# A change to a kernel

A Trainium2 kernel in Tile. Each change is traced through the code before it is run; then its result is given, and at the end why.

## The inputs

From the reference program:

~~~python
D_MODEL = 1024
BATCH = 1
SEQ = 1024
DEPTH = 2
DEC_BATCH = 8
DEC_SEQ = 8
PAST_LEN = 8192
PAGE_SIZE = 128
N_MIXERS = 2
N_S5_LAYERS = (DEPTH + 1) // 2
N_RWKV_LAYERS = DEPTH // 2
S5_GROUP = 16
S5_GROUPS = D_MODEL // S5_GROUP
S5_STATE = 64
RWKV_HEAD = 64
RWKV_HEADS = D_MODEL // RWKV_HEAD
DECAY_LORA = 64
AAA_LORA = 64
MV_LORA = 32
GATE_LORA = 128
RWKV_GN_EPS = 64e-5
MEM_TOKENS = 256
XA_HEADS = 4
XA_HEAD_DIM = D_MODEL // XA_HEADS
D_FF = 4 * D_MODEL
LN_EPS = 1e-5
DEEPNORM_ALPHA = (2.0 * DEPTH) ** 0.25
DEEPNORM_BETA = (8.0 * DEPTH) ** -0.25
kernel_name = "s5_rwkv7_memxattn_deepnorm_step"
~~~

The reference program's inputs, by name, type and shape:

~~~text
x_prompt: float32 [1, 1024, 1024]
x_sample: float32 [8, 8, 1024]
mem_prompt: float32 [1, 256, 1024]
cache_mem_k: float32 [2, 8, 256, 4, 256]
cache_mem_v: float32 [2, 8, 256, 4, 256]
state_s5_re: float32 [1, 8, 64, 64]
state_s5_im: float32 [1, 8, 64, 64]
state_rwkv: float32 [1, 8, 16, 64, 64]
state_shift: float32 [1, 8, 1024]
ln_g: float32 [2, 3, 1024]
ln_b: float32 [2, 3, 1024]
s5_a_re: float32 [1, 64, 64]
s5_a_im: float32 [1, 64, 64]
s5_log_dt: float32 [1, 64]
s5_b_re: float32 [1, 64, 64, 16]
s5_b_im: float32 [1, 64, 64, 16]
s5_c_re: float32 [1, 64, 16, 64]
s5_c_im: float32 [1, 64, 16, 64]
s5_d: float32 [1, 1024]
s5_w_glu_v: float32 [1, 1024, 1024]
s5_w_glu_g: float32 [1, 1024, 1024]
rwkv_mu: float32 [1, 6, 1024]
rwkv_w_r: float32 [1, 1024, 1024]
rwkv_w_k: float32 [1, 1024, 1024]
rwkv_w_v: float32 [1, 1024, 1024]
rwkv_w_o: float32 [1, 1024, 1024]
rwkv_w0: float32 [1, 1024]
rwkv_w1: float32 [1, 1024, 64]
rwkv_w2: float32 [1, 64, 1024]
rwkv_a0: float32 [1, 1024]
rwkv_a1: float32 [1, 1024, 64]
rwkv_a2: float32 [1, 64, 1024]
rwkv_v0: float32 [0, 1024]
rwkv_v1: float32 [0, 1024, 32]
rwkv_v2: float32 [0, 32, 1024]
rwkv_g1: float32 [1, 1024, 128]
rwkv_g2: float32 [1, 128, 1024]
rwkv_k_k: float32 [1, 1024]
rwkv_k_a: float32 [1, 1024]
rwkv_r_k: float32 [1, 16, 64]
rwkv_lnx_g: float32 [1, 1024]
rwkv_lnx_b: float32 [1, 1024]
xa_w_q: float32 [2, 1024, 1024]
xa_w_k: float32 [2, 1024, 1024]
xa_w_v: float32 [2, 1024, 1024]
xa_w_o: float32 [2, 1024, 1024]
mlp_w1: float32 [2, 1024, 4096]
mlp_w2: float32 [2, 4096, 1024]
~~~

## The kernel

This version passes the check below. Parts that the changes do not touch are left out, as marked.

~~~python
import math
from contextlib import ExitStack
import concourse.bass as bass
import concourse.tile as tile
from concourse import mybir
from concourse.masks import make_identity
F32 = mybir.dt.float32
F32R = mybir.dt.float32r
I32 = mybir.dt.int32
AF = mybir.ActivationFunctionType
ALU = mybir.AluOpType
AX = mybir.AxisListType
PSUM = bass.MemoryType.PSUM
# ... lines 14 to 22 left out
class Parts:
    def __init__(s, t):
        s.t, s.o = t, 0
    def tile(s, shape, dtype, name):
        n = math.prod(shape[1:])
        t = s.t[:, s.o:s.o + n]
        s.o += n
        names = "abcd"[:len(shape) - 1]
        return t.rearrange(f"p ({' '.join(names)}) -> p {' '.join(names)}", **dict(zip(names, shape[1:])))
    def seek(s, o):
        s.o = o
class Net:
    def __init__(s, nc, tc, I, O):
        s.nc, s.tc, s.I, s.O = nc, tc, I, O
# ... lines 37 to 39 left out
    def mul(s, e, out, a, b):
        e.tensor_tensor(out=out, in0=a, in1=b, op=ALU.mult)
    def add(s, e, out, a, b):
        e.tensor_tensor(out=out, in0=a, in1=b, op=ALU.add)
    def sub(s, e, out, a, b):
        e.tensor_tensor(out=out, in0=a, in1=b, op=ALU.subtract)
    def mm(s, out, lhsT, rhs, start=True, stop=True, **k):
        s.lastmm = s.t.matmul(out=out, lhsT=lhsT, rhs=rhs, start=start, stop=stop, **k)
    def mm3(s, ps, wh, wl, xh, xl, first, last):
        s.mm(ps, wh, xh, first, False)
        s.mm(ps, wh, xl, False, False)
        s.mm(ps, wl, xh, False, last)
    def split(s, src, hi, lo, elo=None):
        s.a.copy(out=hi, in_=src)
        s.lastlo = (elo or s.v).tensor_tensor(out=lo, in0=src, in1=hi.bitcast(F32), op=ALU.subtract)
    def wtile(s, src, e=None, cols=1024, rows=128):
        raw = s.raw.tile([128, 1024], F32, name="raw")[:rows, :cols]
        s.load = s.d.dma_start(out=raw, in_=src)
        hi, lo = (s.even(s.wp, 1024, n)[:rows, :cols] for n in ("wh", "wl"))
        s.a.copy(out=hi, in_=raw)
        s.lastlo = (e or s.g).tensor_tensor(out=lo, in0=raw, in1=hi.bitcast(F32), op=ALU.subtract)
# ... lines 61 to 86 left out
    def consts(s, pool):
        nc = s.nc
        s.ident = pool.tile([128, 128], F32, name="ident")
        make_identity(nc, s.ident)
# ... lines 91 to 96 left out
    def cmul(s, pool, orr, oi, ar, ai, br, bi, e=None, nm="c"):
# ... lines 98 to 103 left out
        t1 = view(pool.tile([128, 512], F32, name=nm + "m1", tag=nm + "m1"))
        t2 = view(pool.tile([128, 512], F32, name=nm + "m2", tag=nm + "m2"))
        s.mul(e, t1, ar, br)
        s.mul(e, t2, ai, bi)
        t3 = view(pool.tile([128, 512], F32, name=nm + "m3", tag=nm + "m3"))
        t4 = view(pool.tile([128, 512], F32, name=nm + "m4", tag=nm + "m4"))
        s.mul(e, t3, ar, bi)
        s.mul(e, t4, ai, br)
        s.sub(e, orr, t1, t2)
        s.add(e, oi, t3, t4)
    def rnd(s, out, x, scale):
        v = s.v
        v.tensor_scalar(out=out, in0=x, scalar1=scale, scalar2=None, op0=ALU.mult)
        v.tensor_scalar(out=out, in0=out, scalar1=MAGIC, scalar2=None, op0=ALU.add)
        v.tensor_scalar(out=out, in0=out, scalar1=MAGIC, scalar2=None, op0=ALU.subtract)
    def horner(s, out, r, cs, first):
        s.v.tensor_scalar(out=out, in0=r, scalar1=first, scalar2=None, op0=ALU.mult)
        for c in cs:
            s.v.scalar_tensor_tensor(out=out, in0=out, scalar=c, in1=r, op0=ALU.add, op1=ALU.mult)
    def expx(s, P, out, x):
# ... lines 124 to 130 left out
        v.scalar_tensor_tensor(out=r, in0=k, scalar=-0.693359375, in1=x2, op0=ALU.mult, op1=ALU.add)
        v.scalar_tensor_tensor(out=r, in0=k, scalar=2.12194440e-4, in1=r, op0=ALU.mult, op1=ALU.add)
        s.horner(out, r, [1 / 720, 1 / 120, 1 / 24, 1 / 6, 0.5, 1.0], 1 / 5040)
        v.tensor_scalar(out=out, in0=out, scalar1=1.0, scalar2=None, op0=ALU.add)
        v.tensor_scalar(out=k, in0=k, scalar1=127.0, scalar2=8388608.0, op0=ALU.add, op1=ALU.mult)
        v.tensor_copy(out=ki, in_=k)
        s.mul(v, out, out, ki.bitcast(F32))
    def sincos(s, P, sn, cs, x):
# ... lines 139 to 142 left out
        for c in C2PI:
            v.scalar_tensor_tensor(out=r, in0=k, scalar=-c / 4, in1=src, op0=ALU.mult, op1=ALU.add)
# ... lines 145 to 147 left out
        v.scalar_tensor_tensor(out=ps, in0=ps, scalar=1.0, in1=r, op0=ALU.add, op1=ALU.mult)
# ... lines 149 to 151 left out
        v.scalar_tensor_tensor(out=k, in0=q, scalar=-4.0, in1=k, op0=ALU.mult, op1=ALU.add)
        v.scalar_tensor_tensor(out=q, in0=k, scalar=-1.0, in1=k, op0=ALU.mult, op1=ALU.max)
        kc, ks = r, r2
        v.tensor_scalar(out=kc, in0=q, scalar1=-1.0, scalar2=1.0, op0=ALU.mult, op1=ALU.add)
        v.tensor_scalar(out=ks, in0=q, scalar1=-1.0, scalar2=2.0, op0=ALU.mult, op1=ALU.add)
# ... lines 157 to 162 left out
        s.sub(v, cs, k, q)
    def unit(s, P, c, sn):
# ... lines 165 to 169 left out
        v.tensor_scalar(out=q, in0=q, scalar1=-0.5, scalar2=1.5, op0=ALU.mult, op1=ALU.add)
        s.mul(v, c, c, q)
        s.mul(v, sn, sn, q)
    def s5_setup(s, P, sm):
# ... lines 174 to 176 left out
        def T(nm):
            return (P if nm in ("mag8", "fre", "fim") else sm).tile([128, 64], F32, name=nm)
        dt, x1, ang = T("dt"), T("x1"), T("ang")
        s.expx(sm, dt, ldt)
# ... lines 181 to 183 left out
        s.expx(sm, mag, x1)
# ... lines 185 to 188 left out
        s.sincos(sm, un_s, un_c, ang)
        er, ei = sm.tile([128, 9, 64], F32, name="er"), sm.tile([128, 9, 64], F32, name="ei")
# ... lines 191 to 194 left out
        def bc(t, m, n=64):
            return t.unsqueeze(1).to_broadcast([128, m, n])
        def T2(nm):
            return sm.tile([128, 32], F32, name=nm)
        for m in (1, 2, 4):
            s.cmul(sm, er[:, m + 1:2 * m + 1], ei[:, m + 1:2 * m + 1], er[:, 1:m + 1], ei[:, 1:m + 1],
                   bc(er[:, m], m), bc(ei[:, m], m), g, "p")
        den, t1, nre = T("den"), T("t1_"), T("nre")
        s.fre, s.fim = T("fre"), T("fim")
        s.mul(v, den, lre, lre)
        s.mul(g, t1, lim, lim)
        s.add(v, den, den, t1)
        v.reciprocal(out=den, in_=den)
        g.tensor_scalar(out=nre, in0=er[:, 1], scalar1=-1.0, scalar2=0.0, op0=ALU.add, op1=ALU.add)
        s.mul(g, s.fre, nre, lre)
        s.mul(g, t1, ei[:, 1], lim)
        s.add(g, s.fre, s.fre, t1)
        s.mul(g, s.fre, s.fre, den)
        s.mul(g, s.fim, ei[:, 1], lre)
        s.mul(g, t1, nre, lim)
        s.sub(g, s.fim, s.fim, t1)
        s.mul(g, s.fim, s.fim, den)
# ... lines 217 to 222 left out
        a.copy(out=s.e8, in_=er[:, 8])
        a.activation(out=s.i8[0:64], in_=ei[0:64, 8], func=AF.Copy, scale=-1.0)
        a.copy(out=s.i8[64:128], in_=ei[64:128, 8])
# ... lines 226 to 230 left out
                              in_=src[r].rearrange("p (b h i) -> p b h i", h=2, i=2)[:, :, h])
        for i in range(3):
            c2, s2 = T2(f"uc{i}"), T2(f"us{i}")
            s.cmul(sm, c2, s2, uc, us, uc, us)
            uc, us = c2, s2
        s.unit(sm, uc, us)
        s.loC, s.loS = P.tile([128, 16, 32], F32, name="loC"), P.tile([128, 16, 32], F32, name="loS")
        s.hiC, s.hiS = P.tile([128, 8, 32], F32, name="hiC"), P.tile([128, 8, 32], F32, name="hiS")
        for C, S in ((s.loC, s.loS), (s.hiC, s.hiS)):
            v.memset(C[:, 0], 1.0)
            v.memset(S[:, 0], 0.0)
        v.tensor_copy(out=s.loC[:, 1], in_=uc)
        v.tensor_copy(out=s.loS[:, 1], in_=us)
        def doubled(C, S, n):
            m = 1
            while 2 * m < n:
                lo, hi = m + 1, 2 * m + 1
                s.cmul(sm, C[:, lo:hi], S[:, lo:hi], C[:, 1:m + 1], S[:, 1:m + 1], bc(C[:, m], m, 32), bc(S[:, m], m, 32))
                m *= 2
                if 2 * m >= n and hi < n:
                    c = n - hi
                    s.cmul(sm, C[:, hi:n], S[:, hi:n], C[:, 1:c + 1], S[:, 1:c + 1], bc(C[:, m], c, 32), bc(S[:, m], c, 32))
        doubled(s.loC, s.loS, 16)
# ... lines 254 to 293 stand in the diff
            return x_.unsqueeze(2).to_broadcast([128, 4, n, 16])
        CA = s.uca.tile([128, 4, 9, 16], F32, name="CA")
        m2 = tb().rearrange("p (g t c) -> p g t c", g=4, c=16)
        s.mul(g, CA, ch(cr, 9), tab(s.P1, 9))
        s.mul(g, m2, ch(ci, 9), tab(s.P2, 9))
        s.add(g, CA, CA, m2)
        bx = tb()[:, :512].rearrange("p (g t c) -> p g t c", g=4, c=16)
# ... lines 301 to 320 stand in the diff
        kv = Kd.rearrange("(q c) t -> c q t", q=4)
        for j in range(8):
            s.d.dma_start(out=T[(7 - j) * 16:(8 - j) * 16, :, 16 * j:128], in_=kv[0:16, :, 0:128 - 16 * j])
        def hl(tile_, hi):
            r = tile_[:, :, 2 * b:2 * b + 2].rearrange("p n g -> p g n")
            return (r.unsqueeze(3) if hi else r.unsqueeze(2)).to_broadcast([128, 2, 8, 16])
        def t2():
            return tb()[:, :256].rearrange("p (g h l) -> p g h l", g=2, l=16)
        c2, s2, r1, r2 = t2(), t2(), t2(), t2()
        s.mul(v, c2, hl(s.hiC, 1), hl(s.loC, 0))
        s.mul(g, r1, hl(s.hiS, 1), hl(s.loS, 0))
        s.sub(v, c2, c2, r1)
        s.mul(v, s2, hl(s.hiS, 1), hl(s.loC, 0))
        s.mul(g, r2, hl(s.hiC, 1), hl(s.loS, 0))
        s.add(v, s2, s2, r2)
        C2, S2 = (B.tile([128, 4, 128], F32, name=n) for n in ("C2", "S2"))
        for src, dst in ((c2, C2), (s2, S2)):
            src = src.rearrange("p g h l -> p g (h l)")
            for i in range(2):
                for h in range(2):
                    a.activation(out=dst[64 * h:64 * h + 64, 2 * i:2 * i + 2], in_=src[64 * i:64 * i + 64], func=AF.Copy,
                                 scale=-1.0 if h and dst is S2 else 1.0)
        return U, CA, BM, T, C2, S2
    def s5_batch(s, B, b, U, CA, BM, T, C2, S2):
        v, a, g, t = s.v, s.a, s.g, s.t
        g0 = 4 * b
        G = slice(g0, g0 + 4)
        W = B.tile([128, 4, 128], F32, name="W")
        Vs = B.tile([128, 4, 128], F32, name="Vs")
        v.memset(W[:, :, 0:1], 0.0)
        for h in range(2):
            pv = s.pss(272).rearrange("p (g n) -> p g n", g=2)
            for q in range(2):
                s.mm(pv[:, q], BM[:, 2 * h + q], U[:, 2 * h + q])
            hs = slice(2 * h, 2 * h + 2)
            a.copy(out=Vs[0:64, hs, 1:128], in_=pv[64:128, :, 0:127])
            a.copy(out=Vs[64:128, hs, 1:128], in_=pv[0:64, :, 0:127])
            a.copy(out=s.VL[:, g0 + 2 * h:g0 + 2 * h + 2], in_=pv[:, :, 127:136])
            s.mul(v, W[:, hs, 1:128], C2[:, hs, 1:128], pv[:, :, 0:127])
        s.mul(g, Vs[:, :, 1:128], Vs[:, :, 1:128], S2[:, :, 1:128])
        s.add(v, W[:, :, 1:128], W[:, :, 1:128], Vs[:, :, 1:128])
        Gt = B.tile([128, 4, 128], F32, name="Gt")
        for q in range(4):
            v.tensor_tensor_scan(out=Gt[:, q], data0=s.mag8[:, g0 + q:g0 + q + 1].to_broadcast([128, 128]), data1=W[:, q],
                                 initial=0.0, op0=ALU.mult, op1=ALU.add)
        Gs = Vs
        a.copy(out=Gs[0:64], in_=Gt[64:128])
        a.copy(out=Gs[64:128], in_=Gt[0:64])
        H = B.tile([128, 4, 136], F32, name="H")
# ... lines 370 to 376 stand in the diff
        a = s.a
        Ys = B.tile([128, 4, 136], F32, name="Ys")
        for h in range(2):
            py = s.psg(272).rearrange("p (g n) -> p g n", g=2)
            for q in range(2):
                gg = 2 * h + q
                s.mm(py[:, q], CA[:, gg, 1:9].rearrange("p t c -> p (t c)"), H[:, gg], True, False)
                s.mm(py[:, q], T[:, gg], U[:, gg], False, True)
            a.copy(out=Ys[:, 2 * h:2 * h + 2], in_=py)
        Yd = dr.tile([128, 4, 136], F32, name="Yd")
        s.d.dma_start(out=Yd, in_=Ys)
        return Yd
    def s5_gather(s, B, k, yd, X):
        Y = B.tile([128, 8, 136], F32, name="Yg", bufs=1)
        for h in range(2):
            s.d.dma_start(out=Y[64 * h:64 * h + 64], in_=yd[h].rearrange("(j c) g n -> (c g) j n", c=16))
        z = B.tile([128, TT], F32, name="z", bufs=1)
        s.a.activation(out=z.rearrange("p (n j) -> p n j", j=8), in_=Y.rearrange("p j n -> p n j"),
                       func=AF.Gelu_apprx_tanh)
        s.split(z, X[0][:, k], X[1][:, k], (s.g, s.v)[k % 2])
    def s5_final(s, P):
        v, a, g = s.v, s.a, s.g
        hs = P.tile([128, 64, 9], F32, name="hls")
        a.copy(out=hs[0:64], in_=s.HL[64:128])
        a.copy(out=hs[64:128], in_=s.HL[0:64])
        s.mul(v, s.HL, s.HL, s.e8.unsqueeze(2).to_broadcast([128, 64, 9]))
        s.mul(g, hs, hs, s.i8.unsqueeze(2).to_broadcast([128, 64, 9]))
        s.add(v, s.VL, s.VL, s.HL)
        s.add(v, s.VL, s.VL, hs)
        s.d.dma_start(out=s.O["s5"], in_=s.VL)
    def s5(s, x, X, filler):
# ... lines 408 to 413 stand in the diff
                for _ in range(8):
                    next(filler)
                s.s5_setup(P, sm)
            B = es.enter_context(tc.tile_pool(reuse_waits="tile", name="s5b", bufs=2))
            s.uca = es.enter_context(tc.tile_pool(reuse_waits="tile", name="s5u", bufs=4))
            Tt = [P.tile([128, 4, 128], F32, name=f"T{i}") for i in range(4)]
            for i in range(4):
                s.g.memset(Tt[i], 0.0)
            tabs, todo, yd = {0: s.s5_tables(B, 0, Tt, dr), 1: s.s5_tables(B, 1, Tt, dr)}, {}, []
            for b in range(17):
                if b < 16:
                    todo[b] = s.s5_batch(B, b, *tabs.pop(b))
                if b < 14:
                    tabs[b + 2] = s.s5_tables(B, b + 2, Tt, dr)
                if b:
                    yd.append(s.s5_outputs(B, dr, *todo.pop(b - 1)))
                    if b % 2 == 0:
# ... lines 431 to 436 stand in the diff
        s.d.dma_start(out=m, in_=s.I["mem"])
        todo = None
        def turned(kd, p, st):
            pt = s.psg(256)
            for i in range(2):
                s.t.transpose(pt[:, i * 128:i * 128 + 128], st[:, i * 128:i * 128 + 128], s.ident)
            vt = s.tm(256)
            s.a.copy(out=vt, in_=pt)
            s.d.dma_start(out=kd[:, 512:1024].rearrange("p (m d) -> p m d", m=2)[:, :, (p % 2) * 128:(p % 2) * 128 + 128],
                          in_=vt.rearrange("p (m d) -> p m d", m=2))
        for l in range(2):
            for nm, o in (("wk", "mk"), ("wv", "mv")):
                for p in range(8):
                    w = s.raw.tile([128, 1024], F32, name="raw")
                    s.d.dma_start(out=w, in_=s.I[nm][l, p])
                    ps = s.psg(256)
                    for k in range(8):
                        s.mm(ps, w[:, k * 128:k * 128 + 128], m[:, k], k == 0, k == 7)
                    st = s.tm(256)
                    s.a.copy(out=st, in_=ps)
                    s.d.dma_start(out=s.O[o][l, p], in_=st)
                    kd = kvd[l][p // 2]
                    if todo:
                        turned(*todo)
                        todo = None
                    if nm == "wk":
# ... lines 463 to 465 left out
                    if l == 1 and nm == "wv" and p == 7:
                        turned(*todo)
                    yield
    def residual(s, x, p, q, c, ps, first):
        t0, W = c
        xa = x[:, p:p + q, t0:t0 + W]
        if first:
            s.v.scalar_tensor_tensor(out=xa, in0=xa, scalar=ALPHA, in1=ps, op0=ALU.mult, op1=ALU.add)
# ... lines 474 to 481 left out
    def lndirect(s, x, p, c, ps):
        t0, W = c
        for k in ([p - 1] if p else []) + ([p] if p == 7 else []):
            s.mm(ps, s.ones, x[:, k, t0:t0 + W], k == 0, k == 7)
# ... lines 486 to 494 left out
    def lnsteps(s, x, c, li, acc, X=None, new=None, bank=None, done=None):
# ... lines 496 to 498 left out
        def total(t):
            ps = (bank or s.pss)(W)
            s.mm(ps, s.ones, t[:, 0], True, False)
            s.mm(ps, s.ones, t[:, 1], False, True)
            return ps
        direct = isinstance(acc, tuple)
        mean = (acc[0] if direct else total(acc)).unsqueeze(1).to_broadcast([128, 4, W])
        for h in range(2):
            s.sub(v, xc[h], xc[h], mean)
# ... lines 508 to 510 left out
        for h in range(2):
            for q in range(2):
                xq = xc[h][:, 2 * q:2 * q + 2]
                if direct:
# ... lines 515 to 519 left out
                    for i in range(2):
                        s.mm(var, s.ones, t[:, i], h == q == i == 0, h == q == i == 1)
# ... lines 522 to 533 left out
        rb = rs.unsqueeze(1).to_broadcast([128, 4, W])
        for h in range(2):
            s.mul(v, xc[h], xc[h], rb)
            for k in range(4 * h, 4 * h + 4):
                xk, b, w = x[:, k, t0:t0 + W], s.lng[:, li, 1, k:k + 1], s.lng[:, li, 0, k:k + 1]
                if direct and k > 5:
                    v.tensor_scalar(out=xk, in0=xk, scalar1=w, scalar2=b, op0=ALU.mult, op1=ALU.add)
# ... lines 541 to 544 left out
            if X is not None:
                hs = slice(4 * h, 4 * h + 4)
                s.split(xc[h], X[0][:, hs, t0:t0 + W], X[1][:, hs, t0:t0 + W], g if li < 1 else (v, g)[h])
    def rsqrt(s, var, bias, eps, W, n=128, tables=True):
# ... lines 549 to 552 left out
        else:
            s.v.tensor_scalar(out=t, in0=var, scalar1=eps, scalar2=None, op0=ALU.add)
            s.v.tensor_scalar(out=y.bitcast(I32), in0=t.bitcast(I32), scalar1=-0.5, scalar2=1597463007.0,
                              op0=ALU.mult, op1=ALU.add)
        for _ in range(1 if tables else 3):
            s.v.scalar_tensor_tensor(out=t, in0=var, scalar=eps, in1=y, op0=ALU.add, op1=ALU.mult)
            s.v.scalar_tensor_tensor(out=t, in0=t, scalar=-0.5, in1=y, op0=ALU.mult, op1=ALU.mult)
            s.v.scalar_tensor_tensor(out=y, in0=t, scalar=1.5, in1=y, op0=ALU.add, op1=ALU.mult)
# ... lines 561 to 595 left out
    def softmax(s, B, ps, n):
        v, a = s.v, s.a
        mx = B.tile([128, 2], F32, name="mx")[:, :n]
        v.reduce_max(out=mx, in_=ps, axis=AX.X, negate=True)
        v.tensor_scalar(out=mx, in0=mx, scalar1=0.0625, scalar2=None, op0=ALU.mult)
        sm = B.tile([128, 2], F32, name="sm")[:, :n]
        pr = s.tmj(n, 256)
        for i in range(n):
            a.activation(out=pr[:, i], in_=ps[:, i], func=AF.Exp, bias=mx[:, i:i + 1], scale=0.0625,
                         accum_out=sm[:, i:i + 1])
        v.reciprocal(out=sm, in_=sm)
        for i in range(n):
            v.tensor_scalar(out=pr[:, i], in0=pr[:, i], scalar1=sm[:, i:i + 1], scalar2=None, op0=ALU.mult)
        return pr
    def attention(s, l, x, X, kvd, after, B, B1, early, begin):
        tc, v, a, g = s.tc, s.v, s.a, s.g
        s.lnexp()
        with ExitStack() as es:
            Q = es.enter_context(tc.tile_pool(reuse_waits="tile", name="at", bufs=1))
            qs = Q.tile([128, 2, 8, 32], F32, name="qs")
            g.memset(qs, 0.0)
            def query(h, c, wq):
                t0, W = CH[c]
                qh, ql = s.odd(Q, [128, 2, 256], "qhl")
                for dt, q, ps in s.banks(2, W, s.psq):
# ... lines 621 to 623 left out
                    if c == LAST:
                        a.copy(out=qs[:, dt, :, 0:8], in_=ps[:, 0, 256:320].rearrange("p (b t) -> p b t", t=8))
# ... lines 626 to 634 left out
            def probs(ps):
                pr = s.softmax(B, ps, 2)
                ph, pl = (t[:, :, :256] for t in s.odd(B1, [128, 2, 320], "phl"))
                pt = s.pss().rearrange("p (m t) -> p m t", m=2)
                for m in range(2):
                    for i in range(2):
                        s.t.transpose(pt[:, m, i * 128:i * 128 + 128], pr[:, i, m * 128:m * 128 + 128], s.ident)
                s.split(pt, ph, pl)
                return ph, pl
            def values(h, c, kh, kl, ph, pl, os):
# ... lines 645 to 652 left out
                if c == LAST:
                    ps = s.pss().rearrange("p (d f t) -> p d f t", d=2, f=2)
                    for dt in range(2):
                        for hf in range(2):
                            s.t.transpose(ps[:, dt, hf], os[:, hf, dt * 128:dt * 128 + 128], s.ident)
# ... lines 658 to 661 left out
            def load(nm, h, b):
                t = s.raw.tile([128, 1024], F32, name="raw")
                s.d.dma_start(out=t, in_=s.I[nm][l, h, b // 2])
                return t[:, :512], t[:, 512:]
            def sprobs(h):
                ps = s.psq().rearrange("p (f m) -> p f m", f=2)
                for hf in range(2):
                    for b in range(4):
# ... lines 670 to 672 left out
                        for dt in range(2):
                            s.mm(ps[32 * b:32 * b + 32, hf], qs[:, dt, 4 * hf + b], sk[:, dt * 256:dt * 256 + 256],
                                 dt == 0, dt == 1)
                return s.softmax(B, ps, 2)
            def turned(pr):
                pt = s.psq().rearrange("p (f m t) -> p f m t", f=2, m=2)
                for hf in range(2):
                    for m in range(2):
                        s.t.transpose(pt[:, hf, m], pr[:, hf, m * 128:m * 128 + 128], s.ident)
                pT = B1.tile([128, 2, 2, 128], F32, name="pT")
                a.copy(out=pT, in_=pt)
                return pT
            def svalues(h, pT):
                po = s.pss().rearrange("p (f d) -> p f d", f=2)
                for hf in range(2):
                    for b in range(4):
# ... lines 689 to 691 left out
                        for m in range(2):
                            s.mm(po[32 * b:32 * b + 32, hf], pT[:, hf, m, 32 * b:32 * b + 32], sv[:, m * 256:m * 256 + 256],
                                 m == 0, m == 1)
                os = pT.rearrange("p f m t -> p f (m t)")
                a.copy(out=os, in_=po)
# ... lines 697 to 721 left out
            for u, (h, c) in enumerate(units):
# ... lines 723 to 732 left out
                if u + 1 == len(units):
                    es.close()
# ... lines 735 to 755 left out
    def layer(s, l, x, X, kvd, norm1, norm2):
        tc, v, a, g = s.tc, s.v, s.a, s.g
        NB = 16
        with tc.tile_pool(reuse_waits="tile", name="ab", bufs=2) as B, tc.tile_pool(reuse_waits="tile", name="ab1", bufs=1) as B1, ExitStack() as es:
            M = []
            def combined(P):
                (ta, W), (tb, _) = P
                n = 4 * W
                R = [[X[h].rearrange("p k t -> p (k t)")[:, i * n:i * n + n].rearrange("p (k t) -> p k t", t=W)
                      for h in range(2)] for i in range(7)]
                s.split(x[:, 0:4, ta:ta + W], *R[0], g)
                for h in (0, 2):
                    b11, b21, b12, b22 = (x[:, k + h:k + h + 2, t:t + W] for t in (ta, tb) for k in (0, 4))
                    def part(i, t, e):
                        s.split(t, *(r[:, h:h + 2] for r in R[i]), e)
                    t1, t2 = s.lnt(P[0]), s.lnt(P[0])
                    s.sub(v, t1, b12, b11)
                    s.sub(v, t2, b22, t1)
                    part(3, t1, g)
                    part(4, t2, v)
                    t3, t4 = s.lnt(P[0]), s.lnacc(P[0])
                    s.sub(v, t4, b21, t2)
                    s.sub(v, t3, b22, b12)
# ... lines 779 to 781 left out
                s.split(x[:, 4:8, tb:tb + W], *R[2], g)
                return R
            def panels1(i):
                raw = []
                for j in range(2):
                    raw.append(s.raw.tile([128, 1024], F32, name="raw"))
                    s.d.dma_start(out=raw[j], in_=s.I["w1"][l, 2 * i + j])
                T = [[s.even(s.wp, 1024, n) for n in ("wh", "wl")] for _ in range(3)]
                H = [[[t[:, o:o + 512] for t in T[i]] for o in (0, 512)] for i in range(3)]
                spare = [X[h].rearrange("p k t -> p (k t)")[:, 8080:8592] for h in range(2)]
                a11, a12, a21, a22 = (r[:, o:o + 512] for r in raw for o in (0, 512))
                s.split(raw[0], *T[0], g)
# ... lines 794 to 796 left out
                s.sub(v, s3, a11, a21)
                s.sub(v, s2, s1, a11)
                s.sub(v, s4, a12, s2)
                s.split(raw[0], *T[1], g)
                s.split(raw[1], *T[2], g)
                return H[0][0], H[0][1], H[1][1], spare, H[2][1], H[1][0], H[2][0]
# ... lines 803 to 805 left out
            def hidden(W):
                n = hid[0]
                hid[0] += 1
                P, nm, m = ((M[0], "hhl", 288), (M[0], "hhl", 288), (B1, "phl", 320), (B1, "ohl", 320))[n % 4]
                return [t[:, :, :W] for t in s.odd(P, [128, 2, m], nm)]
            def up(P, w, R):
                W = P[0][1]
                a11, a12, s4, a22, s1, s2, s3 = w
                b11, b21, b22, t1, t2, t3, t4 = R
                def product(ps, wt, r, first=True):
                    for k in range(4):
                        c = slice(k * 128, k * 128 + 128)
                        s.mm(ps, wt[0][:, c], r[0][:, k], first and k == 0, False, skip_group_check=True)
                        s.mm(ps, wt[0][:, c], r[1][:, k], False, False, skip_group_check=True)
                        s.mm(ps, wt[1][:, c], r[0][:, k], False, k == 3, skip_group_check=True)
                pa, pb, pc, pd = s.psq(W), s.psq(W), s.pss(W), s.pss(W)
# ... lines 822 to 829 left out
                a.copy(out=U, in_=pa)
                product(pb, s2, t2)
                s.add(v, U, U, pb)
                product(pc, s3, t3)
                s.add(v, V, U, pc)
                product(pd, s1, t1)
                s.add(v, pb, V, pd)
                product(pa, a12, b21, False)
                square(0, 0, pa)
                square(1, 1, pb)
# ... lines 840 to 869 left out
            def begin():
                M.append(es.enter_context(tc.tile_pool(reuse_waits="tile", name="ml", bufs=2)))
# ... lines 872 to 874 left out
            norm = s.attention(l, x, X, kvd, norm1, B, B1, early, begin)
# ... lines 876 to 879 left out
            def step():
                while norms and next(norms[0], norms) is norms:
# ... lines 882 to 889 left out
            for n, (P, i) in enumerate(todo):
                if n:
                    if i == 0:
                        R = combined(P)
# ... lines 894 to 911 left out
    def rwkv_consts(s, P):
# ... lines 913 to 918 left out
        s.v.tensor_scalar(out=s.rv[:, 5], in0=s.rv[:, 3], scalar1=-1.0, scalar2=1.0, op0=ALU.mult, op1=ALU.add)
        s.v.tensor_scalar(out=s.rv[:, 0:2], in0=s.rv[:, 0:2], scalar1=0.5, scalar2=None, op0=ALU.mult)
# ... lines 921 to 923 left out
    def shifted(s, P, c, x):
# ... lines 925 to 928 left out
        for h, e in ((0, g), (1, v)):
# ... lines 930 to 932 left out
            if c == 0:
                s.sub(e, d[:, :, 1:n], x[:, ks, 0:n - 1], xc[:, :, 1:n])
                e.tensor_scalar(out=d[:, :, 0:1], in0=xc[:, :, 0:1], scalar1=-1.0, scalar2=0.0, op0=ALU.mult, op1=ALU.add)
            else:
                s.sub(e, d[:, :, 0:n], x[:, ks, t0 - 1:t0 + n - 1], xc)
            if c == LAST:
                dl = d[:, :, n:].rearrange("p k (b t) -> p k b t", t=8)
                xs = x[:, ks, NP:].rearrange("p k (b t) -> p k b t", t=8)
                s.sub(g, dl[:, :, :, 1:8], xs[:, :, :, 0:7], xs[:, :, :, 1:8])
                s.sub(g, dl[:, :, :, 0], s.sh[:, ks], xs[:, :, :, 0])
            ds.append(d)
        return ds
    def mixed(s, i, c, x, d):
        t0, W = CH[c]
        for k, q, m in s.banks(8, W, s.tm):
            for e in range(q):
                s.v.scalar_tensor_tensor(out=m[:, e], in0=d[(k + e) // 4][:, (k + e) % 4], scalar=s.mu[:, i, k + e:k + e + 1],
                                         in1=x[:, k + e, t0:t0 + W], op0=ALU.mult, op1=ALU.add)
            yield k, q, m
    def mixes(s, c, x, d, lg, D):
        t0, W = CH[c]
        ps = s.psg(W)
        for k, q, m in s.mixed(5, c, x, d):
            for e in range(q):
                s.mm(ps, lg[:, k + e], m[:, e], k + e == 0, k + e == 7)
        t = s.tm(W)
        s.a.activation(out=t, in_=ps, func=AF.Tanh, scale=0.5)
        s.g.tensor_scalar(out=t, in0=t, scalar1=0.5, scalar2=0.5, op0=ALU.mult, op1=ALU.add)
# ... lines 961 to 981 left out
    def solve(s, v, M, Th, tm, n, load, store):
        with s.tc.issue_after(s.ready[0].ins) if v is s.v else ExitStack():
# ... lines 984 to 987 left out
        for j in range(31):
            m = 31 - j
            tmp = tm[:n, :(j + 1) * m].rearrange("p (c i) -> p c i", i=m)
            s.mul(v, tmp, M[:n, j:j + 1, j + 1:32].to_broadcast([n, j + 1, m]),
                  Th[:n, 0:j + 1, j:j + 1].to_broadcast([n, j + 1, m]))
            s.add(v, Th[:n, 0:j + 1, j + 1:32], Th[:n, 0:j + 1, j + 1:32], tmp)
        store(Th, M)
    def rwkv_r(s, x, X, D):
        tc, v, a, g = s.tc, s.v, s.a, s.g
        E = math.exp(-0.5)
        with ExitStack() as es:
            P = es.enter_context(tc.tile_pool(reuse_waits="tile", name="r1", bufs=1))
# ... lines 1000 to 1003 left out
            for i, m in ((0, 1), (1, 4)):
                r = slice(64 * i, 64 * i + 64)
                s.mul(v, lw[:, 1, :, r], lw[:, 0, :, r], s.mu[:, m].unsqueeze(2).to_broadcast([128, 8, 64]))
# ... lines 1007 to 1009 left out
            raw = s.raw.tile([128, 1024], F32, name="raw")
            s.d.dma_start(out=raw, in_=s.I["wa2"])
            s.split(raw, wah, wal, g)
            hid = s.odd(P, [128, TT], "hid")
            def lora(c, d):
                t0, W = CH[c]
                ps = s.psg(W)
                for k in range(8):
                    s.mm(ps, lw[:, 0, k], x[:, k, t0:t0 + W], k == 0, False)
                for k in range(8):
                    s.mm(ps, lw[:, 1, k], d[k // 4][:, k % 4], False, k == 7)
# ... lines 1021 to 1024 left out
            T = es.enter_context(tc.tile_pool(reuse_waits="tile", name="r1u", bufs=2))
            def unit(p, q, c, ps):
# ... lines 1027 to 1031 left out
                for r, dst, vi in ((slice(0, 64), cs, 0), (slice(64, 128), al, 1)):
# ... lines 1033 to 1038 left out
                    g.tensor_scalar(out=dst, in0=dst, scalar1=0.5, scalar2=0.5, op0=ALU.mult, op1=ALU.add)
                for e in range(q):
                    v.tensor_tensor_scan(out=cs[:, e], data0=scm[:, :W], data1=cs[:, e], initial=0.0,
                                         op0=ALU.mult, op1=ALU.add)
# ... lines 1043 to 1046 left out
                a.copy(out=s.PL[:, p:p + q, 4 * c:4 * c + 4], in_=pc[:, :, 0:4, 63])
                if c == LAST:
                    a.copy(out=s.PL[:, p:p + q, 16:24], in_=pc[:, :, 4].rearrange("p e (c t) -> p e c t", t=8)[:, :, :, 7])
# ... lines 1050 to 1052 left out
            with tc.tile_pool(reuse_waits="tile", name="r1d", bufs=1) as Q:
# ... lines 1054 to 1069 left out
    def rwkv_k(s, x, X, D):
        tc, v, a, g = s.tc, s.v, s.a, s.g
        E = math.exp(-0.5)
        with tc.tile_pool(reuse_waits="tile", name="k1d", bufs=1) as Q, tc.tile_pool(reuse_waits="tile", name="k1u", bufs=2) as T:
# ... lines 1074 to 1080 left out
            def t2(n, q, W, **k):
                return T.tile([128, 512], F32, name=n, **k)[:, :q * W].rearrange("p (e t) -> p e t", e=q)
            def load(p, q, c):
                t0, W = CH[c]
                cs, al = t2("cs", q, W), t2("al", q, W) if p < 2 else x[:, p:p + q, t0:t0 + W]
# ... lines 1086 to 1089 left out
            def unit(p, q, c, ps, cs, al):
                t0, W = CH[c]
                pc = t2("pc", q, W)
# ... lines 1093 to 1097 left out
                k2, y = t2("k2", q, W), t2("y", q, W, bufs=3)
# ... lines 1099 to 1105 left out
                s.mm(pn, bo, k2.rearrange("p e t -> p (e t)"))
# ... lines 1107 to 1111 left out
                v.scalar_tensor_tensor(out=y, in0=n2, scalar=-2.0, in1=y, op0=ALU.add, op1=ALU.mult)
                for e in range(q):
                    v.scalar_tensor_tensor(out=pm[:, e, :, 1:], in0=pc_[:, e, :, 1:], scalar=sc(2, e), in1=pc[:, e, :, 0:63],
                                           op0=ALU.mult, op1=ALU.mult)
                    v.tensor_scalar(out=pm[:, e, :, 0], in0=pc_[:, e, :, 0], scalar1=sc(2, e), scalar2=None, op0=ALU.mult)
# ... lines 1117 to 1129 left out
            def removals(p, q, c, pmt, pm, y, kb):
                t0, W = CH[c]
                dg = Dg[0]
# ... lines 1133 to 1210 left out
    def rwkv_vg(s, x, X, D):
        tc, v, a, g = s.tc, s.v, s.a, s.g
        TL = [(t, min(128, TT - t)) for t in range(0, TT, 128)]
        with tc.tile_pool(reuse_waits="tile", name="v1", bufs=1, side="right") as P:
# ... lines 1215 to 1265 left out
    def rwkv_scan(s, x, D):
        tc, v, a, g = s.tc, s.v, s.a, s.g
        L, U_, R1, R2 = slice(0, 64), slice(64, 128), slice(0, 32), slice(32, 64)
        with tc.tile_pool(reuse_waits="tile", name="r2f", bufs=1) as F, tc.tile_pool(reuse_waits="tile", name="r2", bufs=2) as B, \
# ... lines 1270 to 1281 left out
            def prep(ci, bn=None, own=None):
# ... lines 1283 to 1323 left out
                pb = s.psg(16).rearrange("p (h e) -> p h e", h=2)
# ... lines 1325 to 1374 left out
            def outputs(ci, E, Y):
                R = slice(64 * (ci % 2), 64 * (ci % 2) + 64)
# ... lines 1377 to 1384 left out
                return [s.ps.tile([128, 512], F32, name="py", tag="py", bufs=2).rearrange("p (i t) -> p i t", i=8)
                        for _ in range(2)]
            def finish(k, Y, bn, y=None):
                n = 64 if k == 8 else 128
                R = slice(0, n)
# ... lines 1390 to 1414 left out
            def store(k, y, n):
                R = slice(0, n)
# ... lines 1417 to 1423 left out
            def out(c, p0):
# ... lines 1425 to 1429 left out
                for i in range(2):
                    pi = ps[:, i] if c else get()[:, :w]
                    raw = s.raw.tile([128, 1024], F32, name="raw")
# ... lines 1433 to 1530 left out
            smp = sample(sp.enter_context(tc.tile_pool(reuse_waits="tile", name="r2s", bufs=1)), Parts(x.rearrange("p k t -> p (k t)")))
# ... lines 1532 to 1539 left out
            for ci in range(16):
                E = Es.pop(ci)
                if ci == 2:
                    sp.close()
                    W = es.enter_context(tc.tile_pool(reuse_waits="tile", name="r2w", bufs=1))
# ... lines 1545 to 1591 left out
def build(nc, tc, I, O, upto=None):
    n = Net(nc, tc, I, O)
    with ExitStack() as es:
        def pool(*a, **k):
            return es.enter_context(tc.tile_pool(*a, reuse_waits="tile", **k))
# ... lines 1597 to 1599 left out
        n.ps = ps.enter_context(tc.tile_pool(reuse_waits="tile", name="ps1", bufs=1, space=PSUM))
# ... lines 1601 to 1604 left out
        D = {nm: dr.tile([TT, 1024], F32, name="d_" + nm) for nm in ("v", "g")}
        D["kb"] = dr.tile([17, 128, 8, 2, 64], F32, name="d_kb")
        for nm in ("a", "r"):
            D[nm] = dr.tile([17, 128, 8, 64], F32, name="d_" + nm)
# ... lines 1609 to 1619 left out
        if upto != "r_ln":
            with tc.tile_pool(reuse_waits="tile", name="xs", bufs=1, side="right") as xp:
                X = xparts(xp)
                mp = es.enter_context(ExitStack())
                filler = n.memkv(mp.enter_context(tc.tile_pool(reuse_waits="tile", name="mp", bufs=1, side="right")), kvd)
                with tc.tile_pool(reuse_waits="tile", name="raw1", bufs=2) as n.raw:
                    n.s5(x, X, filler)
                with tc.tile_pool(reuse_waits="tile", name="raw2", bufs=3) as n.raw, tc.tile_pool(reuse_waits="tile", name="wp1", bufs=6) as n.wp, tc.tile_pool(reuse_waits="tile", name="ln1", bufs=1) as n.lnp:
                    with tc.tile_pool(reuse_waits="tile", name="ac1", bufs=1) as n.accp:
# ... lines 1629 to 1637 left out
        with tc.tile_pool(reuse_waits="tile", name="raw3", bufs=2) as n.raw, tc.tile_pool(reuse_waits="tile", name="rc", bufs=1) as rc:
# ... lines 1639 to 1644 left out
            with tc.tile_pool(reuse_waits="tile", name="xs2", bufs=1, side="right") as xp:
                X = xparts(xp)
                with tc.tile_pool(reuse_waits="tile", name="wp5", bufs=3) as n.wp:
                    n.rwkv_r(x, X, D)
                with tc.tile_pool(reuse_waits="tile", name="wp9", bufs=5, side="right") as n.wp:
                    n.rwkv_k(x, X, D)
                    n.scan_setup(sc.enter_context(tc.tile_pool(reuse_waits="tile", name="r2p", bufs=1)))
# ... lines 1652 to 1654 left out
            with sc, tc.tile_pool(reuse_waits="tile", name="ps2", bufs=1, space=PSUM) as n.ps:
                n.rwkv_scan(x, D)
        n.ps = pool(name="ps3", bufs=1, space=PSUM)
        with tc.tile_pool(reuse_waits="tile", name="raw4", bufs=3) as n.raw, tc.tile_pool(reuse_waits="tile", name="xs3", bufs=1) as xp, tc.tile_pool(reuse_waits="tile", name="ln3", bufs=1) as n.lnp, \
                tc.tile_pool(reuse_waits="tile", name="wp3", bufs=6) as n.wp:
# ... lines 1660 to 1731 left out
    same = (t[None] // 8) == (t[:, None] // 8)
# ... lines 1733 to 1761 left out
    I = {k: nc.dram_tensor(f"in_{k}_dram", a.shape, mybir.dt.from_np(a.dtype), kind="ExternalInput").ap()
         for k, a in A.items()}
# ... lines 1764 to 1769 left out
~~~

## The check

Each version is built for the chip and then run in the instruction-level simulator with its race detector on. The run must end, and the outputs must be finite and agree with the reference within bounds. A version can fail by a data race, a semaphore race, a deadlock, NaN or inf, wrong values, a read of memory that it has not written, or a refusal by the build. The simulator fills memory that was never written with NaN and refuses most reads of bytes that still belong to an earlier tile. Tile gives a tile its slot at its first write; tiles of one tag take their slots in the order in which the code first writes them, while other ready work may be reordered; a deadlock over slots is found when the kernel is built. The race detector takes semaphore waits and drains, with what follows from them, as order. Queue order serves between TensorE's matmuls and transposes, except in the row-tile case below; on another engine it does not order a compute instruction's write after an earlier compute instruction's read, whatever the distance. It also counts as data races, when nothing orders them, two engines on one PSUM bank and 32-partition quadrant, reads included; two matmuls from different row tiles of one tiling mode into one bank and quadrant; and two Pool instructions in which different Q7 cores both read or both write the same 16 partitions, the cores being counted from each operand's start partition. A wait on an engine's compute instruction covers its earlier compute instructions. Most reads of SBUF or PSUM bytes last written under another tensor's name are refused, padding included.

## Change 1, to the kernel above

~~~diff
--- before.py
+++ after.py
@@ -254,40 +254,39 @@
         s.cmul(sm, s.hiC[:, 1], s.hiS[:, 1], s.loC[:, 8], s.loS[:, 8], s.loC[:, 8], s.loS[:, 8])
         s.unit(sm, s.hiC[:, 1], s.hiS[:, 1])
         doubled(s.hiC, s.hiS, 8)
-        s.h0 = P.tile([128, 64, 8], F32, name="h0")
-        s.d.dma_start(out=s.h0, in_=s.I["h0"])
+        raw = sm.tile([128, 2, 64, 16], F32, name="braw")
+        for b in range(16):
+            s.d.dma_start(out=raw[:, :, 4 * b:4 * b + 4], in_=s.I["s5bc"][b][:, 0:2])
+        t1, t2 = (sm.tile([128, 64, 16], F32, name=n) for n in ("bt1", "bt2"))
+        f_r, f_i = (f.unsqueeze(2).to_broadcast([128, 64, 16]) for f in (s.fre, s.fim))
+        b1, b3 = s.b1[:, 0:64], s.b3[:, 0:64]
+        s.mul(v, b1, f_r, raw[:, 0])
+        s.mul(v, t1, f_i, raw[:, 1])
+        s.sub(v, b1, b1, t1)
+        s.mul(v, b3, f_r, raw[:, 1])
+        s.mul(v, t2, f_i, raw[:, 0])
+        s.add(v, b3, b3, t2)
+        for t in (s.b1, s.b3):
+            v.memset(t[:, 64], 0.0)
         s.VL = P.tile([128, 64, 9], F32, name="VL")
         s.HL = P.tile([128, 64, 9], F32, name="HL")
         s.sd = P.tile([128, 16], F32, name="sd")
         s.d.dma_start(out=s.sd, in_=s.I["s5d"])
         s.dm = P.tile([128, 16], F32, name="dm")
         s.d.dma_start(out=s.dm, in_=s.I["dmask"])
+        s.mul(v, s.dg, s.dm.unsqueeze(1).to_broadcast([128, 16, 16]), s.sd.unsqueeze(2).to_broadcast([128, 16, 16]))
     def s5_tables(s, B, b, Tt, dr):
         v, a, g, t = s.v, s.a, s.g, s.t
         g0 = 4 * b
         G = slice(g0, g0 + 4)
-        bcr = B.tile([128, 4, 4, 16], F32, name="bcr")
-        s.d.dma_start(out=bcr, in_=s.I["s5bc"][b])
+        bcr = B.tile([128, 2, 4, 16], F32, name="bcr")
+        s.d.dma_start(out=bcr, in_=s.I["s5bc"][b][:, 2:4])
         U = s.uca.tile([128, 4, 136], F32, name="U")
         s.d.dma_start(out=U, in_=s.I["u5"][:, G])
-        br, bi, cr, ci = (bcr[:, i] for i in range(4))
+        cr, ci = (bcr[:, i] for i in range(2))
+        b1, b3 = s.b1[:, G], s.b3[:, G]
         def tb():
             return B.tile([128, 576], F32, name="tb", tag="tb", bufs=5)
-        def sm(nm):
-            return B.tile([128, 4, 16], F32, name=nm)
-        f_r = s.fre[:, G].unsqueeze(2).to_broadcast([128, 4, 16])
-        f_i = s.fim[:, G].unsqueeze(2).to_broadcast([128, 4, 16])
-        b1, b2, b3, b4 = sm("b1"), sm("b2"), sm("b3"), sm("b4")
-        s.mul(v, b1, f_r, br)
-        s.mul(v, b2, f_i, bi)
-        s.mul(v, b3, f_r, bi)
-        s.mul(v, b4, f_i, br)
-        s.sub(v, b1, b1, b2)
-        s.add(v, b3, b3, b4)
-        Bst = B.tile([128, 5, 16], F32, name="Bst")
-        v.memset(Bst[:, 4], 0.0)
-        v.tensor_copy(out=Bst[0:64, 0:4], in_=b1[0:64])
-        v.tensor_copy(out=Bst[64:128, 0:4], in_=b3[64:128])
         def tab(tile_, n):
             return tile_[:, 0:n, G].rearrange("p t g -> p g t").unsqueeze(3).to_broadcast([128, 4, n, 16])
         def ch(x_, n):
@@ -301,20 +300,22 @@
         by = tb()[:, :512].rearrange("p (g t c) -> p g t c", g=4, c=16)
         s.mul(v, bx, ch(b1, 8), tab(s.Q1, 8))
         s.mul(v, by, ch(b3, 8), tab(s.Q2, 8))
-        s.add(v, bx, bx, by)
         pb = s.psq()
         for q in range(4):
-            t.transpose(pb[:, q * 128:q * 128 + 128], bx[:, q].rearrange("p t c -> p (t c)"), s.ident)
+            for b_ in (bx, by):
+                s.mm(pb[:, q * 128:q * 128 + 128], b_[:, q].rearrange("p t c -> p (t c)"), s.ident, b_ is bx, b_ is by)
         BM = B.tile([128, 4, 128], F32, name="BM")
         a.copy(out=BM.rearrange("p g m -> p (g m)"), in_=pb)
+        Bst = tb()[:, :80].rearrange("p (g c) -> p g c", c=16)
+        a.copy(out=Bst[0:64], in_=s.b1[0:64, g0:g0 + 5])
+        a.copy(out=Bst[64:128], in_=s.b3[64:128, g0:g0 + 5])
         pk = s.psq(128)
         for q in range(4):
             s.mm(pk[32 * q:32 * q + 32], Bst[:, q:q + 2].rearrange("p g c -> p (g c)"),
                  CA[:, q, 0:8].rearrange("p t c -> p (t c)"))
         Ks = B.tile([128, 128], F32, name="Ks")
-        a.copy(out=Ks, in_=pk)
-        v.scalar_tensor_tensor(out=Ks[:, 0:16], in0=s.dm, scalar=s.sd[:, b:b + 1], in1=Ks[:, 0:16],
-                               op0=ALU.mult, op1=ALU.add)
+        a.copy(out=Ks[:, 16:128], in_=pk[:, 16:128])
+        s.add(v, Ks[:, 0:16], s.dg[:, b], pk[:, 0:16])
         Kd = dr.tile([128, 128], F32, name="Kd")
         s.d.dma_start(out=Kd, in_=Ks)
         T = Tt[b % 4]
@@ -370,7 +371,7 @@
         s.mul(v, Gt, Gt, C2)
         s.mul(g, Gs, Gs, S2)
         s.sub(v, H[:, :, 0:128], Gt, Gs)
-        a.copy(out=H[:, :, 128:136], in_=s.h0[:, G])
+        s.d.dma_start(out=H[:, :, 128:136], in_=s.I["h0"][:, G])
         a.copy(out=s.HL[:, G], in_=H[:, :, 127:136])
         return U, CA, T, H
     def s5_outputs(s, B, dr, U, CA, T, H):
@@ -408,6 +409,10 @@
         tc = s.tc
         P = Parts(x.rearrange("p k t -> p (k t)"))
         with tc.tile_pool(reuse_waits="tile", name="s5d", bufs=3, space=DRAM) as dr, ExitStack() as es:
+            C = es.enter_context(tc.tile_pool(reuse_waits="tile", name="s5c", bufs=1))
+            place = P.o
+            s.b1, s.b3 = (p.tile([128, 65, 16], F32, name=n) for p, n in ((P, "b1"), (C, "b3")))
+            s.dg = P.tile([128, 16, 16], F32, name="dg")
             with tc.tile_pool(reuse_waits="tile", name="s5s", bufs=1) as sm:
                 s.prm = sm.tile([128, 4, 64], F32, name="prm")
                 s.d.dma_start(out=s.prm, in_=s.I["s5p"])
@@ -431,6 +436,7 @@
                         s.s5_gather(B, b // 2 - 1, yd[-2:], X)
                 for _ in range(4 if b == 16 else 1):
                     next(filler)
+            P.seek(place)
             s.s5_final(P)
     def memkv(s, mp, kvd):
         m = mp.tile([128, 8, 256], F32, name="mem")
~~~

### Trace

1. Hunks in order.
- Setup: `s.h0` is dropped. New `sm` tiles are `braw` [128,2,64,16], filled by 16 DMAs, and `bt1`, `bt2` [128,64,16]. VectorE writes `b1`, `b3` for all 64 groups and memsets group 64.
- Setup end: `s.dg` = `dm` × `sd`, shape [128,16,16].
- `s5_tables` head: `bcr` shrinks to [128,2,4,16]; the per-batch `b1`..`b4` and the old `Bst` go.
- `s5_tables` middle: the `bx + by` add and the transposes become matmul pairs into `pb`. `Bst` becomes a `tb` tile written by ScalarE. `pk` is now read by ScalarE and by VectorE.
- `s5_batch`: `H[:, :, 128:136]` comes by DMA from `s.I["h0"]`.
- `s5`: new pool `s5c` holds `b3`; `b1` and `dg` are carved from `x` through `P`; `place` is recorded.
- `s5` end: `P.seek(place)` before `s5_final`.

2. Setup loads. `s5bc[b]` filled the old [128,4,4,16] `bcr`, so `[:, 0:2]` is [128,2,4,16] and matches `raw[:, :, 4b:4b+4]`. Trip 0 writes groups 0:4, trip 7 writes 28:32, trip 15 writes 60:64, so all of `braw` is written. `raw[:, 0]` is the old `br` and `raw[:, 1]` the old `bi`. Then b1 = fr·br − fi·bi and b3 = fr·bi + fi·br, the removed formulas. `[:, 2:4]` gives `cr`, `ci` as `bcr[:, 0]`, `bcr[:, 1]`. All VectorE inputs start at partition 0.

3. Are `s.fre`, `s.fim` written before this read? They are finished earlier in `s5_setup`, ending at `s.mul(g, s.fim, s.fim, den)`, and Tile places the GpSimd-to-VectorE wait from the tile history. `dg[p, b, c] = dm[p, c] * sd[p, b]`, so `s.dg[:, b]` equals the old `dm * sd[:, b]` term.

4. The tag `tb` has `bufs=5`. Per call the first writes come in this order: `m2`, `bx`, `by`, `Bst`, `c2`, `r1`, `s2`, `r2`. That is eight tiles against seven before. Can a tile need a slot whose release depends on itself?
- `m2`, `bx`, `by`, `Bst`, `c2` take five slots.
- `r1` needs any one slot. `m2` frees after `s.add(g, CA, CA, m2)`, which needs no later `tb` tile.
- `s2` needs another. `bx` and `by` free after the `pb` matmuls, which need only a `psq` bank, and `r2` takes the second of them.
- `Bst` frees after the `pk` matmuls, which need `CA` and a bank.
- `c2` and `r1` are live together, as are `s2` and `r2`: four at most.
- The next call's `m2` and `bx` wait on `Bst`, `r1` or `r2`, all released by earlier code.

Every release comes from instructions written before the waiting write, so no cycle forms. The buffer count of `psq` is left out; its two calls here are unchanged.

5. The matmul pairs into `pb`. `s.mm(out, lhsT, rhs)` computes `lhsT.T @ ident`, the transpose of the [128,128] slice, in fp32 like the other `F32` matmuls of this function. `pb` spans 4 × 128 fp32 columns, one bank. For q=0, `bx` has start true and writes columns 0:128; `by` has start false and adds. For q=1, `bx` starts on columns 128:256.

Does that start damage q=0? The Trainium skill, "PSUM — Partial Sum Buffer", states that a first matmul clears the written bits of the whole bank but not the data. It also states that matmuls complete in program order. Group 0 is closed by `b_ is by` before group 1 opens, and columns 0:128 get no later matmul. q=3 ends the same way on 384:512. The sum is bxᵀ + byᵀ, equal to the old transposed sum. All eight matmuls use 128 rows, so there is no row-tile pair.

6. `Bst` is a [128,5,16] view of 80 columns. For b=0 it copies groups 0:5; for b=15, groups 60:65, in bounds of 65, with group 64 zeroed by `v.memset(t[:, 64], 0.0)`. Partitions 0:64 and 64:128 are both written, so every byte that `Bst[:, q:q + 2]` reads is written under this tile.

For b<15 the fifth group is now the next batch's data instead of zero. Does it reach an output? At q=3 the `lhsT` columns 16:32 are group 4 and land in `pk` partitions 112:128. `kv = Kd.rearrange("(q c) t -> c q t", q=4)` has c of 32, and the loads take `kv[0:16, ...]`, rows 32q to 32q+15. Rows 112:128 are finite and never loaded into `T`.

7. Two engines on `pk`: `a.copy(out=Ks[:, 16:128], in_=pk[:, 16:128])` and `s.add(v, Ks[:, 0:16], s.dg[:, b], pk[:, 0:16])` read one bank over all four quadrants. Before the change only ScalarE read `pk`. The same skill page warns that two readers on one bank and quadrant collide even at disjoint columns, so an order is needed. The data gives none: the reads and the `Ks` writes are disjoint.

Both operands are slices of the one tile `pk`. Tile serializes any pair of two engines on the same bank within one tensor, and this code is outside `tile_critical`, so a semaphore wait goes between them. `s5_batch` relies on that same tracking, where `a.copy(..., in_=pv[...])` and `s.mul(v, W..., pv[:, :, 0:127])` share `pv`. The add has one PSUM input and one SBUF input, which is legal. Together the two writes cover `Ks` columns 0:128 before the `Kd` DMA.

8. The `h0` DMA. `s.I["h0"]` filled a [128,64,8] tile, so `[:, G]` is [128,4,8], matching `H[:, :, 128:136]`, with runs of 8 contiguous elements. `a.copy(out=s.HL[:, G], in_=H[:, :, 127:136])` and the `H[:, gg]` matmul read it, and Tile adds the DMA waits. The slot is still taken in code order. The removed `a.copy` carried the wait on the `h0` load.

9. Carving from `x`. `b1` takes 65 × 16 = 1040 elements and `dg` 256, from `place` to `place + 1296`. Dropping `h0` returns 512, a net growth of 784. After the seek, `hs` takes 64 × 9 = 576 elements from `place`, over `b1`.

Is `b1` dead by then? Its last readers are in `s5_tables(B, 15, ...)`, issued at b=13. `hs` is a view of the same tensor `x`, so the name is unchanged and Tile orders the ScalarE writes after those reads. `VL`, `HL`, `e8`, `i8` are carved after `place + 1296`, since `s5_setup` runs later, so `hs` misses them. The seek saves the 576, leaving the peak 208 above the old one. `TT` and several `P.tile` lines are left out, so the total cannot be formed.

10. SBUF. `sm` grows by 8192 + 4096 + 4096 bytes per partition, and `s5c` adds 4160 for the whole phase. Pool `s5b` loses `Bst`, the four `b` tiles and half of `bcr`, about 3.7 KiB at `bufs=2`. The other pool sizes are left out, so no sum is made. `C` enters `es` before `sm` opens and closes after `B` and `uca`, a proper nesting.

11. Weighing. The printed lines show no certain fault. What stays open is space, in SBUF during setup and inside `x`, which rests on omitted lines. The riskiest new access is the VectorE read `pk[:, 0:16]` beside the ScalarE copy from the same bank. It is closed by `pk = s.psq(128)`, which makes both operands one tile that Tile serializes by bank. The version is expected to pass.

Verdict before the run: it passes the check (chance of passing: 77 in 100).

### Result

The version passed the check. It also gave the right result on a Trainium2 chip.

## Why change 1 passed

A near version failed with a data race:

~~~text
PsumBankConflict: PSUM bank conflict (core 0): PE WRITE(pq_607) and the earlier PE WRITE(pq_607) both use PSUM bank 4, partitions 0-31, and nothing orders them: the earlier instruction is PE instruction #75 and engine PE is only synchronized with PE instructions through #56. PSUM collision: two Tensor Engine matmuls from different row tiles (stationary operands at SBUF partitions 0 and 64, tiling mode 64x32) write the same PSUM bank quadrant (partitions 0-31 and 0-31) without ordering. The PE array runs different row tiles of one tiling mode concurrently; on trn2 this is NRT error 1004 (PSUM_COLLISION) at 4 or more fp32 columns per matmul and silently wrong sums at 1-2 columns.
[cut]
~~~

From that version to this one:

~~~diff
--- before.py
+++ after.py
@@ -307,9 +307,11 @@
         BM = B.tile([128, 4, 128], F32, name="BM")
         a.copy(out=BM.rearrange("p g m -> p (g m)"), in_=pb)
+        Bst = tb()[:, :80].rearrange("p (g c) -> p g c", c=16)
+        a.copy(out=Bst[0:64], in_=s.b1[0:64, g0:g0 + 5])
+        a.copy(out=Bst[64:128], in_=s.b3[64:128, g0:g0 + 5])
         pk = s.psq(128)
         for q in range(4):
-            for r, b_ in ((slice(0, 64), s.b1), (slice(64, 128), s.b3)):
-                s.mm(pk[32 * q:32 * q + 32], b_[r, g0 + q:g0 + q + 2].rearrange("p g c -> p (g c)"),
-                     CA[r, q, 0:8].rearrange("p t c -> p (t c)"), b_ is s.b1, b_ is s.b3)
+            s.mm(pk[32 * q:32 * q + 32], Bst[:, q:q + 2].rearrange("p g c -> p (g c)"),
+                 CA[:, q, 0:8].rearrange("p t c -> p (t c)"))
         Ks = B.tile([128, 128], F32, name="Ks")
         a.copy(out=Ks[:, 16:128], in_=pk[:, 16:128])
~~~

The easiest place to break was the `pk` product, which needs `s.b1` on partitions 0:64 and `s.b3` on 64:128 as its stationary operand. This version joins them first: `a.copy(out=Bst[0:64], ...)` and `a.copy(out=Bst[64:128], ...)` fill one tile. Each q then issues one matmul with `Bst[:, q:q + 2]`, 128 rows from partition 0, into its own quadrant `pk[32 * q:32 * q + 32]`.

The near version skipped `Bst` and accumulated two 64-row matmuls, `r` = `slice(0, 64)` and `slice(64, 128)`, into the same `pk` partitions. The message matches. It names stationary operands at partitions 0 and 64, tiling mode 64x32, both writing bank 4, partitions 0-31, which is q=0. The message gives no source line; `pq_607` is likely `pk`.

The deciding rule comes from the message and from the Trainium skill, "PSUM — Partial Sum Buffer", which agree. Different row tiles of one tiling mode run concurrently, so queue order does not separate their writes to one bank and quadrant. At 128 columns that raises error 1004; no chip run of the near version is shown. The kernel before the change was protected by its VectorE-built `Bst`. The new `pb` pairs also use all 128 rows.

The trace in hindsight. The row-tile check came in step 5 for `pb` only; step 6 traced `Bst` without naming the collision it prevents on `pk`. Step 10's "about 3.7 KiB" is slightly high: 640 + 2048 + 1024 = 3712 bytes, 3.6 KiB. Steps 4, 9 and 10 rested on left-out lines: the `psq` buffer count, `TT`, the other pools. Step 9's placing of `e8` and `i8` in `P` was a guess. The build settles space and the `tb` slots. The clean race run settles step 7's ordering on `pk`.

To carry over. When a change feeds a matmul accumulation from operands that sit on different partition ranges, check the start partition and row count of each stationary operand. Two row tiles of one tiling mode writing one PSUM bank and quadrant are not ordered by the TensorE queue, while one 128-row matmul on a joined tile has no such pair.
